# A change to a kernel

A Trainium2 kernel in raw Bass. Each change is traced through the code before it is run; then its result is given, and at the end why.

## The inputs

From the reference program:

~~~python
D_MODEL = 1024
BATCH = 1
SEQ = 1024
DEPTH = 1
CHUNK = 64
Q_BLOCK = 128
MLA_HEADS = 8
QK_NOPE_DIM = 64
QK_ROPE_DIM = 32
QK_HEAD_DIM = QK_NOPE_DIM + QK_ROPE_DIM
V_HEAD_DIM = 64
Q_LORA_RANK = 256
KV_LORA_RANK = 128
ROPE_THETA = 10000.0
CONV_WIDTH = D_MODEL // 2
CONV_KERNEL = 31
N_BRANCHES = 2
N_GROUPS = 4
EXPERTS_PER_GROUP = 8
N_EXPERTS = N_GROUPS * EXPERTS_PER_GROUP
TOP_K_IN_GROUP = 2
EXPERT_FF = 256
EPS = 1e-6
IN_SIZES = (Q_LORA_RANK, KV_LORA_RANK, QK_ROPE_DIM, 2 * CONV_WIDTH, N_BRANCHES * D_MODEL)
IN_COLS = sum(IN_SIZES)
IN_SPLITS = tuple(int(v) for v in np.cumsum(IN_SIZES)[:-1])
kernel_name = "hybrid_mla_conformer_hiermoe_block"
~~~

The reference program's inputs, by name, type and shape:

~~~text
x: float32 [1, 1024, 1024]
positions: int32 [1, 1024]
g_mix: float32 [1, 1024]
w_in: float32 [1, 1024, 3488]
g_q_lora: float32 [1, 256]
w_uq: float32 [1, 256, 768]
g_kv_lora: float32 [1, 128]
w_ukv: float32 [1, 128, 1024]
g_qk_q: float32 [1, 96]
g_qk_k: float32 [1, 96]
w_o_mla: float32 [1, 512, 1024]
w_dw: float32 [1, 31, 512]
b_dw: float32 [1, 512]
g_conv_ln: float32 [1, 512]
b_conv_ln: float32 [1, 512]
w_conv_out: float32 [1, 512, 1024]
b_gates: float32 [1, 2048]
w_out: float32 [1, 1024, 1024]
g_ffn: float32 [1, 1024]
w_group_router: float32 [1, 1024, 4]
b_group_router: float32 [1, 4]
w_expert_router: float32 [1, 1024, 32]
b_expert_router: float32 [1, 32]
w_e_gate: float32 [1, 32, 1024, 256]
w_e_up: float32 [1, 32, 1024, 256]
w_e_down: float32 [1, 32, 256, 1024]
~~~

## The kernel

This version passes the check below. Parts that the changes do not touch are left out, as marked.

~~~python
import concourse.bass as bass
from concourse import mybir
from contextlib import ExitStack
F32 = mybir.dt.float32
F32R = mybir.dt.float32r
BF16 = mybir.dt.bfloat16
I32 = mybir.dt.int32
U32 = mybir.dt.uint32
ALU = mybir.AluOpType
ACT = mybir.ActivationFunctionType
AX = mybir.AxisListType
P = 128
D = 1024
T = 1024
NTILE = T // P
KD = D // P
# ... lines 17 to 25 left out
NG, EPG, FF = 4, 8, 256
NE = NG * EPG
# ... lines 28 to 31 left out
MAXB = 2 * T // P + NE
SLOTS = 4
NBT = MAXB + SLOTS
# ... lines 35 to 40 left out
def build(nc, x, positions, g_mix, w_in, g_q_lora, w_uq, g_kv_lora, w_ukv, g_qk_q, g_qk_k,
# ... lines 42 to 44 left out
    K = 1024
    base = (nc.sbuf_base + 127) // 128 * 128
    at = {"top": base}
    def place(name, shape, dt, offset):
        return nc.alloc_sbuf_tensor_at(name, shape, dt, offset=offset)
# ... lines 50 to 54 left out
    def small(name, shape, dt=F32):
        n = 2 if dt == BF16 else 4
        for s in shape[1:]:
            n *= s
        return place(name, shape, dt, room(n))
    R1 = room(64 * K)
    R2 = room(64 * K)
    R3 = room(32 * K)
    R6 = room(24 * K)
# ... lines 64 to 82 left out
    pr = place("pr", [P, 2, T], F32, R1 + 48 * K)
    pT = place("pT", [P, 2, T], F32, R1 + 56 * K)
    wuq = place("wuq", [P, 2, HEADS * QK], F32, R6)
    On = place("On", [P, HEADS * VD], F32, R6 + 6 * K)
    wukv = place("wukv", [P, HEADS * (NOPE + VD)], F32, R6 + 8 * K)
    qn = place("qn", [P, HEADS, QK], F32, R6 + 12 * K)
    kn = place("kn", [P, HEADS, QK], F32, R6 + 15 * K)
    sq2 = place("sq2", [P, HEADS, QK], F32, R6 + 18 * K)
    tmpr = place("tmpr", [P, HEADS, ROPE], F32, R6 + 21 * K)
    qdT = place("qdT", [P, 3, P], F32, R6 + 22 * K)
    lnt = [place(f"lnt{c}", [P, T], F32, o) for c, o in enumerate((QTO, QTO + 4 * K, R3 + 16 * K, R3 + 20 * K))]
    lnr = place("lnr", [P, T], F32, R3 + 25 * K)
    aT = [place("aT_hi", [P, 8, T], F32R, R1), place("aT_lo", [P, 8, T], F32R, R1 + 32 * K)]
    wout = place("wout", [P, KD, D], F32, R3)
    x1 = place("x1", [P, NTILE, D], F32, R1)
    xb = place("xb", [P, 2, D], F32, R1 + 32 * K)
    h2 = place("h2", [P, 2, D], F32, R1 + 40 * K)
    h2T = place("h2T", [P, 2, KD, P], F32, R1 + 48 * K)
    sq7 = place("sq7", [P, D], F32, R1 + 56 * K)
    gffb = place("gffb", [P, D], F32, R1 + 60 * K)
    WO = (R2, R2 + 24 * K, R1 + 32 * K, R6)
    wgu = [place(f"wgu{i}", [P, KD, 2 * FF], F32, o) for i, o in enumerate(WO)]
    wed = [place(f"wed{i}", [P, 2, D], F32, o + 16 * K) for i, o in enumerate(WO)]
# ... lines 106 to 116 stand in the diff
    mrow = small("mrow", [1, 2, P], BF16)
    before = small("before", [P, P], BF16)
    ones_b = small("ones_b", [P, P], BF16)
    one_row = small("one_row", [1, P])
    vecs = place("vecs", [48, P], F32, R6 + 14 * K)
# ... lines 122 to 124 left out
    dwr = place("dwr", [TAPS * NC, P], F32, R6 + 14 * K + 512)
    dwc = small("dwc", [P, TAPS * NC])
    posi = place("posi", [NTILE, P], I32, R6 + 15 * K)
    posf = place("posf", [NTILE, P], F32, R6 + 15 * K + 512)
# ... lines 129 to 131 left out
    ang = place("ang", [P, NTILE, HALF], F32, R2 + 36 * K)
    turns = place("turns", [P, NTILE, HALF], F32, R2 + 36 * K + 512)
    sincos = small("sincos", [P, 2, NTILE, HALF])
    krr = small("krr", [P, NTILE, ROPE])
    krt = place("krt", [P, NTILE, ROPE], F32, R3 + 29 * K)
# ... lines 137 to 144 left out
    wr = place("wr", [P, KD, NG + NE], F32, R6)
    br = place("br", [1, NG + NE], F32, R6 + 2 * K)
    lg = place("lg", [P, NTILE, NG], F32, R6 + 3 * K)
    le = place("le", [P, NTILE, NE], F32, R6 + 4 * K)
    pen = place("pen", [P, NTILE, NG], F32, R6 + 5 * K)
    tg = place("tg", [P, NTILE, NG], F32, R6 + 5 * K + 512)
    oh = [place(f"oh{i}", [P, NTILE, NE], F32, R3 + 12 * K + i * K) for i in range(2)]
    te = place("te", [P, NTILE, NE], F32, R3 + 14 * K)
    ab = small("ab", [P, NTILE, NE], BF16)
    s8 = [small(f"s8_{i}", [P, NTILE]) for i in range(6)]
    wt = small("wt", [P, 2, NTILE])
    pre = place("pre", [P, NTILE + 1, NE], F32, R3 + 17 * K)
    nb = small("nb", [P, NE])
    incl = small("incl", [P, NE])
    b128 = small("b128", [P, NE])
    rank = place("rank", [P, NTILE, NE], F32, R3 + 15 * K)
# ... lines 161 to 174 stand in the diff
    bexp_f = small("bexp_f", [1, NBT])
# ... lines 176 to 182 stand in the diff
    rcol = [small(f"rcol{i}", [P, 1], I32) for i in range(2)]
    eps = small("eps", [P, 1])
    mhalf = small("mhalf", [P, 2, HEADS])
# ... lines 186 to 194 stand in the diff
    ctx = ExitStack()
    with ctx:
        ctx.enter_context(nc.allow_non_contiguous_dma(reason="small per-channel vectors"))
        def sem(name):
            return ctx.enter_context(nc.semaphore(name))
# ... lines 200 to 206 stand in the diff
        h2_out = [sem("h2_out0"), sem("h2_out1")]
        consts, ident_ok = sem("consts"), sem("ident_ok")
        vec_t, vec_c = sem("vec_t"), sem("vec_c")
        dch, ach, pch = sem("dve_chain"), sem("act_chain"), sem("pool_chain")
        s_ss, s_rs, s_xn, s_xt, s_hp, s_hi, s_lo = [sem(n) for n in
            ("sumsq", "rstd", "x_scaled", "x_transposed", "h_product", "h_hi", "h_lo")]
        dn_hi, dn_lo, dn_ps, dn_ev = [sem(n) for n in ("wdn_hi_ok", "wdn_lo_ok", "down_ps", "down_sb")]
        u_hi, u_lo, u_mm, u_ev = [sem(n) for n in ("unit_hi", "unit_lo", "unit_mm", "unit_ev")]
        u_sg = sem("glu_sigmoid")
        down_rs, head_ss, head_rs = sem("down_rstd"), sem("head_ss"), sem("head_rstd")
        conv_done = sem("conv_done")
        ss3_ok, qd_ok, sin_in, sin_ok, tab_ok = [sem(n) for n in ("ss3_ok", "qd_ok", "sin_in", "sin_ok", "tab_ok")]
        ln_mu, ln_d, ln_sq, ln_var, ln_sd, ln_y, ln_u = [sem(n) for n in ("ln_mu", "ln_d", "ln_sq", "ln_var", "ln_sd", "ln_y", "ln_u")]
        m_full, m_free = sem("misc_full"), sem("misc_free")
        qk_raw, qk_sq, qk_ok, qT_ok = [sem(n) for n in ("qk_raw", "qk_sq", "qk_ok", "qT_ok")]
        sc_ok, mx_ok, ex_ok, pt_ok, pt_a, pt_d, pv_ok = [sem(n) for n in
            ("scores", "row_max", "probs", "probs_T_ps", "probs_T_a", "probs_T_d", "pv")]
        on_ok = sem("attn_norm")
        sp_hi, sp_lo = sem("branch_hi"), sem("branch_lo")
        yab, yab_used, mg_ok = sem("branches_ps"), sem("branches_used"), sem("merged")
# ... lines 227 to 233 stand in the diff
        hg_in = [sem("hg_in0"), sem("hg_in1")]
        hgt_ps, hgt_ok, gu_ps, sil_ok, mid_ok, mt_ps, mt_ok, y_ps, y_a, y_d_ok = [sem(n) for n in
# ... lines 236 to 244 stand in the diff
        wo_v = w_o_mla[0].rearrange("(k p) c -> p k c", p=P)
        wco_v = w_conv_out[0].rearrange("(k p) c -> p k c", p=P)
        def unit_col(u):
            if u < GLU_UNITS:
                return DOWN + (CW if u % 2 == 0 else 0) + (u // 2) * P
# ... lines 250 to 264 left out
        def _(sp):
            sp.dma_start(xs[:, 0, :], x_v[0]).then_inc(x_in[0], 16)
            for row, src, n in ((V_GM, g_mix, 8), (V_BG, b_gates, 16), (V_BD, b_dw, 4),
                                (V_GL, g_conv_ln, 4), (V_BL, b_conv_ln, 4), (V_GQ, g_q_lora, 2),
                                (V_GK, g_kv_lora, 1)):
                sp.dma_start(vecs[row:row + n, :], src[0].rearrange("(a p) -> a p", p=P)).then_inc(small_in, 16)
            for row, src in ((V_NQ, g_qk_q), (V_NK, g_qk_k)):
                for half in range(2):
                    sp.dma_start(vecs[row:row + 1, half * NOPE:(half + 1) * NOPE], src[:, 0:NOPE]).then_inc(small_in, 16)
            sp.dma_start(dwr[:, :], w_dw[0].rearrange("t (c p) -> (t c) p", p=P)).then_inc(small_in, 16)
            sp.dma_start(posi[:, :], positions[0].rearrange("(a p) -> a p", p=P)).then_inc(small_in, 16)
            for j in range(1, NTILE):
                sp.dma_start(xs[:, j, :], x_v[j]).then_inc(x_in[j], 16)
# ... lines 278 to 285 stand in the diff
                if u >= 2:
                    sp.wait_ge(u_hi, u - 1)
                    sp.wait_ge(u_lo, u - 1)
                sp.dma_start(ws_raw[:, u % 2, :, :], win_v[:, :, unit_col(u):unit_col(u) + P]).then_inc(ws_in[u % 2], 16)
            sp.wait_ge(u_hi, IN_UNITS)
            sp.wait_ge(u_lo, IN_UNITS)
            sp.dma_start(wuq[:, :, :], w_uq[0].rearrange("(k p) c -> p k c", p=P)).then_inc(uq_in, 16)
            sp.wait_ge(u_mm, IN_UNITS - 1)
            sp.dma_start(wukv[:, :], w_ukv[0]).then_inc(uq_in, 16)
# ... lines 295 to 308 left out
            sp.dma_start(wr[:, :, NG:NG + NE], w_expert_router[0].rearrange("(k p) c -> p k c", p=P)).then_inc(gff_in, 16)
            sp.dma_start(br[:, 0:NG], b_group_router).then_inc(gff_in, 16)
            sp.dma_start(br[:, NG:NG + NE], b_expert_router).then_inc(gff_in, 16)
# ... lines 312 to 320 left out
            sp.wait_ge(route_ok, 1)
            ntrip = sp.value_load(ntrip_i[0:1, 0:1], min_val=2, max_val=MAXB // SLOTS)
            def load_expert(b, e, used):
                if used is not None:
                    sp.wait_ge(gu_ps, used)
                sp.dma_start(wgu[b][:, :, 0:FF], w_e_gate[0][bass.ds(e, 1), :, :].rearrange("e (k p) f -> p (e k) f", p=P)).then_inc(w_in0[b], 16)
                sp.dma_start(wgu[b][:, :, FF:2 * FF], w_e_up[0][bass.ds(e, 1), :, :].rearrange("e (k p) f -> p (e k) f", p=P)).then_inc(w_in0[b], 16)
                if used is not None:
# ... lines 329 to 337 stand in the diff
                    e = sp.value_load(bexp[0:1, bass.ds(i * SLOTS + (q + SLOTS), 1)], min_val=0, max_val=NE - 1)
# ... lines 339 to 354 stand in the diff
            n = [0]
            def link(ins):
# ... lines 357 to 363 stand in the diff
            g.memset(mean_w[:, :], 1.0 / CW)
            g.memset(tick_a[:, :], 0.0)
            g.memset(eps[:, :], EPS)
            g.memset(mhalf[:, :, :], -0.5)
            g.memset(tick_p[:, :], 0.0)
# ... lines 369 to 374 stand in the diff
                            pattern=[[-1, P]], channel_multiplier=1)
# ... lines 376 to 386 stand in the diff
                return g.tensor_tensor(dst, dst, power, ALU.pow)
            for j in range(NTILE):
                pool.wait_ge(s_ss, j + 1)
                rstd(rs1[:, j:j + 1], ss1[:, j:j + 1], D, mhalf[:, 0, 0:1]).then_inc(s_rs, 1)
            pool.wait_ge(ss3_ok, NTILE)
            for c, width in enumerate((QL, KVL)):
                rstd(ss3[:, c, :], ss3[:, c, :], width, mhalf[:, 0, :]).then_inc(down_rs, 1)
            for t in range(NTILE):
                pool.wait_ge(head_ss, 2 * t + 1)
                link(rstd(ssh[:, 0, :], ssh[:, 0, :], QK, mhalf[:, 0, :]))
                link(g.tensor_tensor(qn[:, :, :], qn[:, :, :], ssh[:, 0, :].unsqueeze(2).broadcast_to([P, HEADS, QK]), ALU.mult))
# ... lines 398 to 400 left out
                g.tensor_tensor(tmpr[:, :, 0:HALF], rot[:, :, HALF:ROPE], rtab[:, 1, t:t + 1, 0:HALF].broadcast_to([P, HEADS, HALF]), ALU.mult)
                link(g.tensor_tensor(tmpr[:, :, HALF:ROPE], rot[:, :, 0:HALF], rtab[:, 1, t:t + 1, HALF:ROPE].broadcast_to([P, HEADS, HALF]), ALU.mult))
                link(g.tensor_tensor(rot, rot, rtab[:, 0, t:t + 1, :].broadcast_to([P, HEADS, ROPE]), ALU.mult))
                g.tensor_tensor(rot, rot, tmpr[:, :, :], ALU.add).then_inc(qk_ok, 1)
                pool.wait_ge(head_ss, 2 * t + 2)
                link(rstd(ssh[:, 1, :], ssh[:, 1, :], QK, mhalf[:, 0, :]))
                g.tensor_tensor(kn[:, :, 0:NOPE], kn[:, :, 0:NOPE], ssh[:, 1, :].unsqueeze(2).broadcast_to([P, HEADS, NOPE]), ALU.mult)
                g.tensor_tensor(kn[:, :, NOPE:QK], krr[:, t:t + 1, :].broadcast_to([P, HEADS, ROPE]),
                                ssh[:, 1, :].unsqueeze(2).broadcast_to([P, HEADS, ROPE]), ALU.mult).then_inc(qk_ok, 1)
# ... lines 410 to 428 stand in the diff
                g.indirect_dma_start(out=hg[b][:, :], out_offset=None, in_=h2_d,
                                     in_offset=bass.IndirectOffsetOnAxis(ap=icol[b][:, 0:1].bitcast(U32), axis=0),
                                     bounds_check=T - 1, oob_is_err=False).then_inc(hg_in[b], 16)
            def scatter(b, count):
                pool.wait_ge(y_a, count + 1)
                pool.sem_inc(pch, 1)
                pool.wait_ge(y_d_ok, count + 1)
                pool.sem_inc(pch, 1)
                g.indirect_dma_start(out=y_d, out_offset=bass.IndirectOffsetOnAxis(ap=rcol[b][:, 0:1].bitcast(U32), axis=0),
                                     in_=yb[b][:, :], in_offset=None,
                                     bounds_check=2 * T - 1, oob_is_err=False).then_inc(y_out[b], 16)
            pool.wait_ge(hg_zero, 2)
            gather(0, 1)
            with pool.Fori(0, ntrip) as i:
                for q in range(SLOTS):
                    gather((q + 1) % 2, i * SLOTS + (q + 2))
                    scatter(q % 2, i * SLOTS + (q + 1))
            for b in range(2):
                pool.wait_ge(y_out[b], ntrip * (8 * SLOTS) + 16)
                pool.sem_inc(y_all, 1)
        @block.scalar
        def _(act):
# ... lines 451 to 466 left out
            act.wait_ge(wdn_in, 16)
            act.wait_ge(s_ss, NTILE)
            a.activation(wdn[0][:, :, :], wdn_raw[:, :, :], ACT.Copy).then_inc(dn_hi, 1)
            for j in range(NTILE):
                act.wait_ge(dn_ps, j + 1)
                a.activation(qd[:, j, :], pb[:, j % 2, 0:DOWN], ACT.Copy).then_inc(dn_ev, 1)
# ... lines 473 to 579 left out
            def half_two(j):
# ... lines 581 to 583 left out
                a.activation(h2T[:, j % 2, :, :], banks(4, 2).rearrange("p (k t) -> p k t", k=KD), ACT.Copy).then_inc(h2t_ok, 1)
            for j in range(NTILE):
# ... lines 586 to 588 left out
                a.activation(sq7[:, :], x1[:, j, :], ACT.Square, accum_out=ss1[:, j:j + 1]).then_inc(ss7, 1)
# ... lines 590 to 592 left out
            for k in range(2):
# ... lines 594 to 596 left out
                else:
                    a.activation(s8[3][:, :], s8[3][:, :], ACT.Exp).then_inc(r_exp, 1)
            act.wait_ge(route_ok, 1)
            ntrip = act.value_load(ntrip_i[0:1, 0:1], min_val=2, max_val=MAXB // SLOTS)
            with act.Fori(0, ntrip) as i:
# ... lines 602 to 608 stand in the diff
        @block.vector
        def _(dve):
            v = nc.vector
            n = [0]
            def link(ins):
# ... lines 614 to 620 stand in the diff
            dve.wait_ge(vec_t, 1)
            v.tensor_copy(vcol[:, 0:NV], pb[:, 6, 0:NV])
            v.tensor_copy(dwc[:, :], pb[:, 6, 64:64 + TAPS * NC])
            link(v.tensor_copy(posc[:, :], pb[:, 6, 256:256 + NTILE]))
            v.memset(vcol[NOPE:P, V_NQ:V_NQ + 2], 1.0)
            v.tensor_scalar(vcol[0:NOPE, V_NQ:V_NQ + 1], vcol[0:NOPE, V_NQ:V_NQ + 1], QK ** -0.5, None, ALU.mult)
            for j in range(NTILE):
# ... lines 628 to 631 left out
                v.tensor_tensor(hp[:, j % 2, :, :], banks(2 * (j % 2), 2).rearrange("p (k t) -> p k t", k=KD),
                                vcol[:, V_GM:V_GM + KD].unsqueeze(2).broadcast_to([P, KD, P]), ALU.mult).then_inc(s_hp, 1)
                dve.wait_ge(s_hi, j + 1)
                v.tensor_tensor(hT[1][:, :, j * P:(j + 1) * P], hp[:, j % 2, :, :],
                                hT[0][:, :, j * P:(j + 1) * P].bitcast(F32), ALU.subtract).then_inc(s_lo, 1)
            dve.wait_ge(dn_hi, 1)
            v.tensor_tensor(wdn[1][:, :, :], wdn_raw[:, :, :], wdn[0][:, :, :].bitcast(F32), ALU.subtract).then_inc(dn_lo, 1)
            def unit_lo(u):
# ... lines 640 to 642 left out
                v.tensor_tensor(ws[1][:, u % 2, :, :], ws_raw[:, u % 2, :, :], ws[0][:, u % 2, :, :].bitcast(F32), ALU.subtract).then_inc(u_lo, 1)
# ... lines 644 to 675 left out
            def rotary_tables():
# ... lines 677 to 690 left out
                v.tensor_tensor(krr[:, :, HALF:ROPE], krr[:, :, HALF:ROPE], krt[:, :, HALF:ROPE], ALU.add).then_inc(tab_ok, 1)
# ... lines 692 to 694 left out
            for u in range(IN_UNITS):
                if u == 0:
                    dve.wait_ge(down_rs, 2)
                    v.tensor_tensor(qd[:, :, 0:QL], qd[:, :, 0:QL], ss3[:, 0, :].unsqueeze(2).broadcast_to([P, NTILE, QL]), ALU.mult)
                    v.tensor_tensor(qd[:, :, QL:QL + KVL], qd[:, :, QL:QL + KVL], ss3[:, 1, :].unsqueeze(2).broadcast_to([P, NTILE, KVL]), ALU.mult).then_inc(qd_ok, 1)
# ... lines 700 to 717 left out
                if u == LN_UNIT:
                    dve.wait_ge(ln_mu, 1)
                    for c in range(NC):
                        v.tensor_tensor(cv[:, c, :], cv[:, c, :], banks(0, 2), ALU.subtract).then_inc(ln_d, 1)
# ... lines 722 to 728 left out
            def misc(kind, t):
                s = at_stage[kind, t]
                M = pb[:, 7, :]
                if kind == "qdT":
                    dve.wait_ge(m_full, s + 1)
                    v.tensor_tensor(qdT[:, :, :], M[:, 0:3 * P].rearrange("p (c t) -> p c t", c=3),
                                    vcol[:, V_GQ:V_GQ + 3].unsqueeze(2).broadcast_to([P, 3, P]), ALU.mult).then_inc(m_free, 1)
                if kind == "q1":
                    dve.wait_ge(qk_sq, 2 * t + 1)
                    v.reduce_sum(ssh[:, 0, :], sq2[:, :, :], axis=AX.X).then_inc(head_ss, 1)
                if kind == "kv1":
                    dve.wait_ge(qk_sq, 2 * t + 2)
                    link(v.reduce_sum(ssh[:, 1, :], sq2[:, :, 0:NOPE], axis=AX.X))
                    v.tensor_scalar(ssh[:, 1, :], ssh[:, 1, :], ss3[:, 2, t:t + 1], None, ALU.add).then_inc(head_ss, 1)
# ... lines 743 to 747 left out
            def rowmax(n):
# ... lines 749 to 752 left out
                v.tensor_reduce(out=nmax[:, n % 2:n % 2 + 1], in_=banks(2 * (n % 2), 2)[:, 0:(j + 1) * P],
                                axis=AX.X, op=ALU.max, negate=True).then_inc(mx_ok, 1)
# ... lines 755 to 758 left out
            for m in range(NTILE * HEADS):
# ... lines 760 to 770 left out
                if h + 1 == HEADS:
# ... lines 772 to 776 left out
                    v.tensor_tensor(On[:, :].rearrange("p (h c) -> p h c", h=HEADS), pb[:, 6, :].rearrange("p (h c) -> p h c", h=HEADS),
                                    rinv[:, :].unsqueeze(2).broadcast_to([P, HEADS, VD]), ALU.mult).then_inc(on_ok, 1)
            for c in range(2):
                dve.wait_ge(sp_hi, c + 1)
                v.tensor_tensor(aT[1][:, 4 + 2 * c:6 + 2 * c, :], cv[:, 2 * c:2 * c + 2, :], aT[0][:, 4 + 2 * c:6 + 2 * c, :].bitcast(F32), ALU.subtract).then_inc(sp_lo, 1)
            for c in range(2):
                dve.wait_ge(sp_hi, c + 3)
                v.tensor_tensor(aT[1][:, 2 * c:2 * c + 2, :], attnT[:, 2 * c:2 * c + 2, :], aT[0][:, 2 * c:2 * c + 2, :].bitcast(F32), ALU.subtract).then_inc(sp_lo, 1)
            unit_lo(IN_UNITS)
            unit_lo(IN_UNITS + 1)
            for c in range(OUT_UNITS):
                dve.wait_ge(u_mm, IN_UNITS + c + 1)
                v.tensor_tensor(gates[:, c, :], gates[:, c, :], banks(4 * (c % 2), 2), ALU.mult)
                v.tensor_tensor(gates[:, KD + c, :], gates[:, KD + c, :], banks(4 * (c % 2) + 2, 2), ALU.mult).then_inc(yab_used, 1)
                dve.wait_ge(yab_used, c + 1)
                v.tensor_tensor(gates[:, c, :], gates[:, c, :], gates[:, KD + c, :], ALU.add).then_inc(mg_ok, 1)
# ... lines 793 to 795 left out
            for j in range(NTILE):
                dve.wait_ge(x1_ps, j + 1)
                dve.wait_ge(xb_in[j % 2], 16 * (j // 2 + 1))
                v.tensor_tensor(x1[:, j, :], xb[:, j % 2, :], banks(2 * (j % 2), 2), ALU.add).then_inc(x1_ok, 1)
# ... lines 800 to 804 left out
                v.scalar_tensor_tensor(out=h2[:, j % 2, :], in0=x1[:, j, :], scalar=rs1[:, j:j + 1], in1=gffb[:, :], op0=ALU.mult, op1=ALU.mult).then_inc(h2_ok, 1)
                if j >= 1:
                    dve.wait_ge(lg_ps, j)
                    v.tensor_copy(lg[:, j - 1, :], pb[:, 6, 0:NG])
                    v.tensor_copy(le[:, j - 1, :], pb[:, 6, NG:NG + NE]).then_inc(lg_ok, 1)
            dve.wait_ge(lg_ps, NTILE)
            v.tensor_copy(lg[:, NTILE - 1, :], pb[:, 6, 0:NG])
            link(v.tensor_copy(le[:, NTILE - 1, :], pb[:, 6, NG:NG + NE]))
            def bc(t, n):
                return t.unsqueeze(2).broadcast_to([P, NTILE, n])
            def row(t, n):
                return t.unsqueeze(1).broadcast_to([P, NTILE, n])
            link(v.reduce_max(s8[0][:, :], lg[:, :, :], axis=AX.X))
            link(v.tensor_tensor(tg[:, :, :], lg[:, :, :], bc(s8[0][:, :], NG), ALU.subtract))
            link(v.scalar_tensor_tensor(out=pen[:, :, :], in0=tg[:, :, :], scalar=0.0, in1=row(down4[:, :], NG), op0=ALU.is_ge, op1=ALU.mult))
            v.reduce_max(s8[1][:, :], pen[:, :, :], axis=AX.X).then_inc(r_in, 1)
            dve.wait_ge(r_in, 1)
            link(v.tensor_tensor(pen[:, :, :], pen[:, :, :], bc(s8[1][:, :], NG), ALU.is_equal))
            link(v.tensor_scalar(pen[:, :, :], pen[:, :, :], -1.0, -MASKED, ALU.add, ALU.mult))
            grp = le[:, :, :].rearrange("p j (g e) -> p (j g) e", g=NG)
            link(v.tensor_tensor(grp, grp, pen[:, :, :].rearrange("p j g -> p (j g)").unsqueeze(2).broadcast_to([P, NTILE * NG, EPG]), ALU.add))
            for c in range(2):
                m = s8[1 + c]
                link(v.reduce_max(m[:, :], le[:, :, :], axis=AX.X))
                link(v.tensor_tensor(te[:, :, :], le[:, :, :], bc(m[:, :], NE), ALU.is_ge))
                link(v.tensor_tensor(te[:, :, :], te[:, :, :], row(down32[:, :], NE), ALU.mult))
                link(v.reduce_max(s8[0][:, :], te[:, :, :], axis=AX.X))
                link(v.tensor_tensor(oh[c][:, :, :], te[:, :, :], bc(s8[0][:, :], NE), ALU.is_equal))
                if c == 0:
# ... lines 834 to 880 stand in the diff
            gathered_T(0, 1)
            with dve.Fori(0, ntrip) as i:
                for q in range(SLOTS):
# ... lines 884 to 903 stand in the diff
            def three(out, w, m, start, stop):
                t_.matmul(out, w(0), m(0), start=start, stop=False)
# ... lines 906 to 912 stand in the diff
            t_.transpose(pb[:, 6, 64:64 + TAPS * NC], dwr[:, :], ident[0:TAPS * NC, 0:TAPS * NC])
            t_.transpose(pb[:, 6, 256:256 + NTILE], posf[:, :], ident[0:NTILE, 0:NTILE]).then_inc(vec_t, 1)
            for j in range(NTILE):
                pe.wait_ge(s_xn, j + 1)
                if j >= 2:
                    pe.wait_ge(s_hp, j - 1)
                for k in range(KD):
                    i = t_.transpose(banks(2 * (j % 2), 2)[:, k * P:(k + 1) * P], xn[:, j % 2, k * P:(k + 1) * P], ident[:, :])
# ... lines 921 to 923 left out
            for j in range(NTILE):
# ... lines 925 to 927 left out
                for k in range(KD):
                    i = three(pb[:, j % 2, 0:DOWN], lambda s: hT[s][:, k, j * P:(j + 1) * P], lambda s: wdn[s][:, k, :], k == 0, k == KD - 1)
# ... lines 930 to 951 left out
            def misc(kind, t):
# ... lines 953 to 960 left out
                if kind in ("q0", "q1"):
                    pe.wait_ge(uq_in, 32)
# ... lines 963 to 968 left out
                if kind in ("qT0", "qT1", "kT0", "kT1"):
                    src = qn if kind[0] == "q" else kn
                    pe.wait_ge(qk_ok, 2 * t + (1 if kind[0] == "q" else 2))
# ... lines 972 to 979 left out
            def scores(n):
# ... lines 981 to 990 left out
                t_.matmul(S[:, w - P:w], mrow[0:1, 0, :], mrow[0:1, 1, :], start=False, stop=True).then_inc(sc_ok, 1)
# ... lines 992 to 1044 left out
            def router(j):
# ... lines 1046 to 1048 left out
                for k in range(KD):
                    i = t_.transpose(banks(4, 2)[:, k * P:(k + 1) * P], h2[:, j % 2, k * P:(k + 1) * P], ident[:, :])
# ... lines 1051 to 1054 left out
                for k in range(KD):
                    t_.matmul(pb[:, 6, 0:NG + NE], h2T[:, j % 2, k, :], wr[:, k, :], start=(k == 0), stop=False)
                t_.matmul(pb[:, 6, 0:NG + NE], one_row[0:1, :], br[0:1, :], start=False, stop=True).then_inc(lg_ps, 1)
            for j in range(NTILE):
                if j >= 2:
                    pe.wait_ge(x1_ok, j - 1)
                for f in range(2):
                    for k in range(KD):
                        i = t_.matmul(pb[:, 2 * (j % 2) + f, :], gates[:, k, j * P:(j + 1) * P], wout[:, k, f * 512:(f + 1) * 512], start=(k == 0), stop=(k == KD - 1))
                i.then_inc(x1_ps, 1)
                if j >= 1:
                    router(j - 1)
            router(NTILE - 1)
            pe.wait_ge(a_ok, 1)
# ... lines 1069 to 1074 stand in the diff
            ntrip = pe.value_load(ntrip_i[0:1, 0:1], min_val=2, max_val=MAXB // SLOTS)
            def gather_T(b, gathers):
                pe.wait_ge(hg_in[b], gathers)
# ... lines 1078 to 1098 stand in the diff
                    for h in range(2):
                        for f in range(2):
                            m = t_.matmul(pb[:, 4 + h, :], midT[:, f, :], wed[q][:, f, h * 512:(h + 1) * 512], start=(f == 0), stop=(f == 1))
                    m.then_inc(y_ps, 1)
_INS = ["x", "positions", "g_mix", "w_in", "g_q_lora", "w_uq", "g_kv_lora", "w_ukv", "g_qk_q", "g_qk_k",
        "w_o_mla", "w_dw", "b_dw", "g_conv_ln", "b_conv_ln", "w_conv_out", "b_gates", "w_out", "g_ffn",
        "w_group_router", "b_group_router", "w_expert_router", "b_expert_router",
        "w_e_gate", "w_e_up", "w_e_down"]
_OUTS = [((1, T, D), "float32")]
def kernel(**inputs):
# ... lines 1109 to 1113 left out
    for name in _INS:
        a = np.ascontiguousarray(inputs[name])
        arrays[f"in_{name}"] = a
        args.append(nc.dram_tensor(f"in_{name}", a.shape, mybir.dt.from_np(a.dtype), kind="ExternalInput").ap())
    for i, (shape, dtype) in enumerate(_OUTS):
        args.append(nc.dram_tensor(f"out_{i}", shape, mybir.dt.from_np(np.dtype(dtype)), kind="ExternalOutput").ap())
# ... lines 1120 to 1122 left out
~~~

## The check

Each version is built for the chip and then run in the instruction-level simulator with its race detector on. The run must end, and the outputs must be finite and agree with the reference within bounds. A version can fail by a data race, a semaphore race, a deadlock, NaN or inf, wrong values, a read of memory that it has not written, or a refusal by the build. The simulator fills memory that was never written with NaN and refuses most reads of bytes that still belong to an earlier tile.

## Change 1, to the kernel above

~~~diff
--- before.py
+++ after.py
@@ -106,11 +106,9 @@
     hg = [place(f"hg{i}", [P, D], F32, R2 + 48 * K + 4 * K * i) for i in range(2)]
     hgT = [place(f"hgT{i}", [P, KD, P], F32, R2 + 56 * K + 4 * K * i) for i in range(2)]
     yb = [place(f"yb{i}", [P, D], F32, R3 + 4 * K * i) for i in range(2)]
-    sil = place("sil", [P, FF], F32, R3 + 8 * K)
-    mid = place("mid", [P, FF], F32, R3 + 9 * K)
+    sil = place("sil", [P, 2, P], F32, R3 + 8 * K)
     midT = place("midT", [P, 2, P], F32, R3 + 10 * K)
-    yg = [place(f"yg{i}", [P, 2, D], F32, R2 + 8 * K * i) for i in range(2)]
-    ob = [place(f"ob{i}", [P, D], F32, R2 + 16 * K + 4 * K * i) for i in range(2)]
+    yg = [place(f"yg{j}", [P, 2, D], F32, R2 + 8 * K * j) for j in range(NTILE)]
     qd = small("qd", [P, NTILE, DOWN])
     ident = small("ident", [P, P])
     mean_w = small("mean_w", [P, P])
@@ -161,14 +159,19 @@
     cmp8 = place("cmp8", [P, NE, 8], F32, R3 + 16 * K)
     pos2 = small("pos2", [P, 2, NTILE])
     pidx = small("pidx", [P, 2, NTILE], I32)
-    phi = small("phi", [P, 2, NTILE], I32)
-    plo = small("plo", [P, 2, NTILE], I32)
-    tidx = small("tidx", [P, 2, NTILE], I32)
-    dst = small("dst", [P, 2, NTILE], I32)
+    phi_i = small("phi_i", [P, 2, NTILE], I32)
+    plo_i = small("plo_i", [P, 2, NTILE], I32)
+    phi = small("phi", [P, 2, NTILE])
+    plo = small("plo", [P, 2, NTILE])
+    yrow = small("yrow", [P, 2, NTILE])
+    iop = place("iop", [P, P], F32, R6 + 6 * K)
+    iob = place("iob", [P, NBT], F32, R6 + 6 * K + 512)
+    ohp = place("ohp", [P, 2 * NTILE, P], F32, R6 + 8 * K)
+    ohb = place("ohb", [P, 2 * NTILE, NBT], F32, R6 + 16 * K)
+    full = small("full", [1, NBT], I32)
     down4 = small("down4", [P, NG])
     down32 = small("down32", [P, NE])
     io8 = small("io8", [P, 8])
-    iob = small("iob", [1, NBT])
     io4 = small("io4", [1, MAXB // SLOTS])
     cmpb = place("cmpb", [1, NBT, NE], F32, R2 + 32 * K)
     cmp4 = small("cmp4", [1, MAXB // SLOTS])
@@ -176,7 +179,7 @@
     bexp = small("bexp", [1, NBT], I32)
     ntrip_f = small("ntrip_f", [1, 1])
     ntrip_i = small("ntrip_i", [1, 1], I32)
-    zer = small("zer", [P, NBT], I32)
+    one32 = small("one32", [P, NE])
     srow = small("srow", [P, NBT], I32)
     stok = small("stok", [P, NBT], I32)
     icol = [small(f"icol{i}", [P, 1], I32) for i in range(2)]
@@ -186,9 +189,7 @@
     tick_a, tick_d, tick_p = [small(f"tick_{e}", [1, 2]) for e in "adp"]
     h2_d = nc.dram_tensor("h2_rows", (T, D), F32, kind="Internal").ap()
     y_d = nc.dram_tensor("y_rows", (2 * T, D), F32, kind="Internal").ap()
-    first_d = nc.dram_tensor("first", (2, P), I32, kind="Internal").ap()
-    slot_d = nc.dram_tensor("slot_tab", (P * NBT, 1), I32, kind="Internal").ap()
-    slot_v = slot_d.rearrange("(p b) o -> p (b o)", p=P)
+    first_d = nc.dram_tensor("first", (2, P), F32, kind="Internal").ap()
     pb = nc.alloc_psum_tensor("pb", [P, 8, 512], F32)
     def banks(a, n):
         return pb[:, a:a + n, :].rearrange("p b f -> p (b f)")
@@ -200,7 +201,7 @@
         x_in = [sem(f"x_in{j}") for j in range(NTILE)]
         small_in = sem("small_in")
         late_in, gff_in = sem("late_in"), sem("gff_in")
-        wdn_in, uq_in, zero_in = sem("wdn_in"), sem("uq_in"), sem("zero_in")
+        wdn_in, uq_in = sem("wdn_in"), sem("uq_in")
         ws_in = [sem("ws_in0"), sem("ws_in1")]
         wout_in = sem("wout_in")
         xb_in = [sem("xb_in0"), sem("xb_in1")]
@@ -227,7 +228,7 @@
         x1_ps, x1_ok, ss7, rs7, h2_ok, h2t_ps, h2t_ok, lg_ps, lg_ok = [sem(n) for n in
             ("x1_ps", "x1_ok", "ss7", "rs7", "h2_ok", "h2T_ps", "h2T_ok", "logits_ps", "logits_ok")]
         r_in, r_exp, a_ok, rc_ps, route_ok = [sem(n) for n in ("r_in", "r_exp", "assign", "rank_ps", "route_ok")]
-        scat, stok_in = sem("slots_scattered"), sem("slots_in")
+        ohpb_ok, slot_ps, slot_ok, iota_ok = [sem(n) for n in ("slot_factors", "slot_ps", "slot_tab", "iota_ok")]
         w_in0 = [sem(f"wgu_in{i}") for i in range(SLOTS)]
         w_in1 = [sem(f"wed_in{i}") for i in range(SLOTS)]
         ic_ok, hg_zero = sem("index_col"), sem("hg_zero")
@@ -236,9 +237,10 @@
             ("hgT_ps", "hgT_ok", "gate_up", "silu", "mid", "midT_ps", "midT_ok", "y_ps", "y_sb_a", "y_sb_d")]
         y_out = [sem("y_out0"), sem("y_out1")]
         y_all = sem("y_all")
-        yg_in = [sem(f"yg_in{i}") for i in range(2)]
+        wt_ok, gu_zero = sem("token_weights"), sem("gate_up_zero")
+        yg_in = [sem(f"yg_in{j}") for j in range(NTILE)]
         ob_ok = sem("ob_ok")
-        o_out = [sem("o_out0"), sem("o_out1")]
+        o_out = sem("o_out")
         x_v = x[0].rearrange("(j p) d -> j p d", p=P)
         out_v = out[0].rearrange("(j p) d -> j p d", p=P)
         win_v = w_in[0].rearrange("(k p) c -> p k c", p=P)
@@ -278,8 +280,6 @@
             sp.dma_start(wdn_raw[:, :, :], win_v[:, :, 0:DOWN]).then_inc(wdn_in, 16)
             sp.dma_start(gqk[:, 0, :], g_qk_q[0].partition_broadcast(P)).then_inc(late_in, 16)
             sp.dma_start(gqk[:, 1, :], g_qk_k[0].partition_broadcast(P)).then_inc(late_in, 16)
-            sp.wait_ge(consts, 1)
-            sp.dma_start(slot_v, zer[:, :]).then_inc(zero_in, 16)
             sp.wait_ge(dn_hi, 1)
             sp.wait_ge(dn_lo, 1)
             for u in range(IN_UNITS):
@@ -329,9 +329,13 @@
                     sp.wait_ge(y_ps, used)
                 sp.dma_start(wed[b][:, :, :], w_e_down[0][bass.ds(e, 1), :, :].rearrange("e (k p) f -> p (e k) f", p=P)).then_inc(w_in1[b], 16)
             for q in range(SLOTS):
+                if q == 1:
+                    sp.wait_ge(hg_in[0], 16)
                 if q == 2:
                     for i in range(2):
                         sp.wait_ge(h2_out[i], 16 * NTILE // 2)
+                if q == 3:
+                    sp.wait_ge(wt_ok, 1)
                 load_expert(q, sp.value_load(bexp[0:1, q:q + 1], min_val=0, max_val=NE - 1), None)
             with sp.Fori(0, ntrip - 1) as i:
                 for q in range(SLOTS):
@@ -339,16 +343,12 @@
                     load_expert(q, e, i * SLOTS + (q + 1))
             sp.wait_ge(y_all, 2)
             y_v = y_d.rearrange("(j p c) d -> j p c d", p=P, c=2)
-            for j in range(NTILE + 1):
-                if j < NTILE:
-                    if j >= 2:
-                        sp.wait_ge(ob_ok, j - 1)
-                    sp.dma_start(yg[j % 2][:, :, :], y_v[j]).then_inc(yg_in[j % 2], 16)
-                if j >= 1:
-                    sp.wait_ge(ob_ok, j)
-                    sp.dma_start(out_v[j - 1], ob[(j - 1) % 2][:, :]).then_inc(o_out[(j - 1) % 2], 16)
-            for i in range(2):
-                sp.wait_ge(o_out[i], 16 * NTILE // 2)
+            for j in range(NTILE):
+                sp.dma_start(yg[j][:, :, :], y_v[j]).then_inc(yg_in[j], 16)
+            for j in range(NTILE):
+                sp.wait_ge(ob_ok, j + 1)
+                sp.dma_start(out_v[j], x1[:, j, :]).then_inc(o_out, 16)
+            sp.wait_ge(o_out, 16 * NTILE)
         @block.gpsimd
         def _(pool):
             g = nc.gpsimd
@@ -357,7 +357,6 @@
                 n[0] += 1
                 ins.then_inc(pch, 1)
                 pool.wait_ge(pch, n[0])
-            g.memset(zer[:, :], 2 * T).then_inc(consts, 1)
             link(g.memset(ident[:, :], 0.0))
             g.affine_select(out=ident[:, :], in_=ident[:, :], compare_op=ALU.not_equal, fill=1.0, base=0,
                             pattern=[[-1, P]], channel_multiplier=1).then_inc(ident_ok, 1)
@@ -369,6 +368,7 @@
             for f in range(HALF):
                 g.memset(invf[:, f:f + 1], float(THETA ** (-f / HALF)))
             g.memset(ones_b[:, :], 1.0)
+            g.memset(one32[:, :], 1.0)
             g.memset(one_row[:, :], 1.0)
             link(g.memset(before[:, :], 0.0))
             g.affine_select(out=before[:, :], in_=before[:, :], compare_op=ALU.is_ge, fill=1.0, base=0,
@@ -376,11 +376,10 @@
             link(g.memset(mrow[:, :, :], 0.0))
             g.memset(mrow[:, 0, 0:CHUNK], 1.0)
             g.memset(mrow[:, 1, CHUNK:P], MASKED)
-            g.iota(dst[:, :, :], pattern=[[1, 2], [2 * P, NTILE]], base=0, channel_multiplier=2)
+            g.iota(yrow[:, :, :], pattern=[[1, 2], [2 * P, NTILE]], base=-2 * T, channel_multiplier=2, allow_small_or_imprecise_dtypes=True)
             g.iota(down4[:, :], pattern=[[-1, NG]], base=NG, channel_multiplier=0, allow_small_or_imprecise_dtypes=True)
             g.iota(down32[:, :], pattern=[[-1, NE]], base=NE, channel_multiplier=0, allow_small_or_imprecise_dtypes=True)
             g.iota(io8[:, :], pattern=[[P, 8]], base=0, channel_multiplier=0, allow_small_or_imprecise_dtypes=True)
-            g.iota(iob[:, :], pattern=[[1, NBT]], base=0, channel_multiplier=0, allow_small_or_imprecise_dtypes=True)
             g.iota(io4[:, :], pattern=[[SLOTS, MAXB // SLOTS]], base=0, channel_multiplier=0, allow_small_or_imprecise_dtypes=True).then_inc(consts, 1)
             def rstd(dst, src, count, power):
                 link(g.tensor_scalar(dst, src, 1.0 / count, EPS, ALU.mult, ALU.add))
@@ -410,19 +409,17 @@
             for j in range(NTILE):
                 pool.wait_ge(ss7, j + 1)
                 rstd(rs1[:, j:j + 1], ss1[:, j:j + 1], D, mhalf[:, 0, 0:1]).then_inc(rs7, 1)
-            pool.wait_ge(route_ok, 1)
-            pool.wait_ge(zero_in, 16)
-            for c in range(2):
-                for j in range(NTILE):
-                    g.indirect_dma_start(out=slot_d, out_offset=bass.IndirectOffsetOnAxis(ap=tidx[:, c, j:j + 1].bitcast(U32), axis=0),
-                                         in_=dst[:, c, j:j + 1], in_offset=None).then_inc(scat, 16)
-            pool.wait_ge(scat, 16 * 2 * NTILE)
-            pool.dma_start(srow[:, :], slot_v).then_inc(stok_in, 16)
-            ntrip = pool.value_load(ntrip_i[0:1, 0:1], min_val=2, max_val=MAXB // SLOTS)
+            g.iota(iop[:, :], pattern=[[1, P]], base=0, channel_multiplier=0, allow_small_or_imprecise_dtypes=True)
+            g.iota(iob[:, :], pattern=[[1, NBT]], base=0, channel_multiplier=0, allow_small_or_imprecise_dtypes=True).then_inc(iota_ok, 1)
+            pool.wait_ge(a_ok, 1)
+            for b in range(2):
+                g.memset(hg[b][:, :], 0.0).then_inc(hg_zero, 1)
+            for b in range(2):
+                pool.dma_start(first_d[b:b + 1, :].rearrange("a p -> p a"), ident[:, 0:1]).then_inc(y_out[b], 16)
             for i in range(2):
                 pool.wait_ge(h2_out[i], 16 * NTILE // 2)
-            for b in range(2):
-                pool.dma_start(first_d[b:b + 1, :].rearrange("a p -> p a"), zer[:, 0:1]).then_inc(y_out[b], 16)
+            pool.wait_ge(route_ok, 1)
+            ntrip = pool.value_load(ntrip_i[0:1, 0:1], min_val=2, max_val=MAXB // SLOTS)
             def gather(b, count):
                 pool.wait_ge(ic_ok, count)
                 pool.sem_inc(pch, 1)
@@ -602,7 +599,7 @@
                 for q in range(SLOTS):
                     nth = i * SLOTS + (q + 1)
                     act.wait_ge(gu_ps, nth)
-                    a.activation(sil[:, :], pb[:, 2, 0:FF], ACT.Silu).then_inc(sil_ok, 1)
+                    a.activation(sil[:, :, :], pb[:, 2, 0:FF].rearrange("p (f t) -> p f t", f=2), ACT.Silu).then_inc(sil_ok, 1)
                     act.wait_ge(y_ps, nth)
                     act.wait_ge(y_out[q % 2], i * (8 * SLOTS) + 16 * (q // 2 + 1))
                     a.activation(yb[q % 2][:, 0:512], pb[:, 4, :], ACT.Copy).then_inc(y_a, 1)
@@ -614,7 +611,7 @@
                 n[0] += 1
                 ins.then_inc(dch, 1)
                 dve.wait_ge(dch, n[0])
-            dve.wait_ge(consts, 2)
+            dve.wait_ge(consts, 1)
             dve.wait_ge(small_in, 16 * 13)
             link(v.tensor_copy(posf[:, :], posi[:, :]))
             v.tensor_copy(posf[:, :], posf[:, :]).then_inc(vec_c, 1)
@@ -834,47 +831,57 @@
                     link(v.scalar_tensor_tensor(out=le[:, :, :], in0=oh[0][:, :, :], scalar=2 * MASKED, in1=le[:, :, :], op0=ALU.mult, op1=ALU.add))
             v.tensor_tensor(ab[:, :, :], oh[0][:, :, :], oh[1][:, :, :], ALU.add).then_inc(a_ok, 1)
             v.tensor_tensor(s8[3][:, :], s8[2][:, :], s8[1][:, :], ALU.subtract).then_inc(r_in, 1)
+            dve.wait_ge(rc_ps, 1)
+            v.memset(pre[:, 0, :], 0.0)
+            link(v.tensor_copy(pre[:, 1:NTILE + 1, :], pb[:, 0, NE * NTILE:2 * NE * NTILE].rearrange("p (j e) -> p j e", j=NTILE)))
+            for j in range(1, NTILE):
+                link(v.tensor_tensor(pre[:, j + 1, :], pre[:, j + 1, :], pre[:, j, :], ALU.add))
+            link(v.tensor_tensor(cmp8[:, :, :], pre[:, NTILE, :].unsqueeze(2).broadcast_to([P, NE, 8]), io8[:, :].unsqueeze(1).broadcast_to([P, NE, 8]), ALU.is_gt))
+            link(v.reduce_sum(nb[:, :], cmp8[:, :, :], axis=AX.X))
+            link(v.tensor_tensor_scan(incl[:, :], one32[:, :], nb[:, :], 0.0, ALU.mult, ALU.add))
+            dve.wait_ge(iota_ok, 1)
+            link(v.tensor_tensor(cmpb[:, :, :], incl[0:1, :].unsqueeze(1).broadcast_to([1, NBT, NE]), iob[0:1, :].unsqueeze(2).broadcast_to([1, NBT, NE]), ALU.is_le))
+            v.tensor_scalar(cmp4[:, :], io4[:, :], incl[0:1, NE - 1:NE], None, ALU.is_lt)
+            link(v.reduce_sum(bexp_f[:, :], cmpb[:, :, :], axis=AX.X))
+            v.tensor_scalar(bexp[:, :], bexp_f[:, :], float(NE - 1), None, ALU.min)
+            link(v.reduce_sum(ntrip_f[:, :], cmp4[:, :], axis=AX.X))
+            v.tensor_copy(ntrip_i[:, :], ntrip_f[:, :]).then_inc(route_ok, 1)
+            v.tensor_tensor(rank[:, :, :], pb[:, 0, 0:NE * NTILE].rearrange("p (j e) -> p j e", j=NTILE), pre[:, 0:NTILE, :], ALU.add)
+            link(v.tensor_tensor(b128[:, :], incl[:, :], nb[:, :], ALU.subtract))
+            link(v.scalar_tensor_tensor(out=rank[:, :, :], in0=row(b128[:, :], NE), scalar=float(P), in1=rank[:, :, :], op0=ALU.mult, op1=ALU.add))
+            for c in range(2):
+                link(v.tensor_tensor(oh[c][:, :, :], oh[c][:, :, :], rank[:, :, :], ALU.mult))
+            for c in range(2):
+                i = v.reduce_sum(pos2[:, c, :], oh[c][:, :, :], axis=AX.X)
+            link(i)
+            link(v.tensor_copy(pidx[:, :, :], pos2[:, :, :]))
+            v.tensor_single_scalar(phi_i[:, :, :], pidx[:, :, :], 7, op=ALU.logical_shift_right)
+            link(v.tensor_single_scalar(plo_i[:, :, :], pidx[:, :, :], P - 1, op=ALU.bitwise_and))
+            v.tensor_copy(phi[:, :, :], phi_i[:, :, :])
+            link(v.tensor_copy(plo[:, :, :], plo_i[:, :, :]))
+            def flat(t):
+                return t.rearrange("p c j -> p (c j)").unsqueeze(2)
+            def count(t, n):
+                return t.unsqueeze(1).broadcast_to([P, 2 * NTILE, n])
+            link(v.tensor_tensor(ohb[:, :, :], flat(phi[:, :, :]).broadcast_to([P, 2 * NTILE, NBT]), count(iob[:, :], NBT), ALU.is_equal))
+            v.tensor_tensor(ohb[:, :, :], ohb[:, :, :], flat(yrow[:, :, :]).broadcast_to([P, 2 * NTILE, NBT]), ALU.mult)
+            v.tensor_tensor(ohp[:, :, :], flat(plo[:, :, :]).broadcast_to([P, 2 * NTILE, P]), count(iop[:, :], P), ALU.is_equal).then_inc(ohpb_ok, 1)
+            dve.wait_ge(slot_ps, 1)
+            link(v.tensor_scalar(srow[:, :], pb[:, 6, 0:NBT], float(2 * T), None, ALU.add))
+            link(v.tensor_single_scalar(stok[:, :], srow[:, :], 1, op=ALU.logical_shift_right))
+            v.tensor_scalar(icol[0][:, :], stok[:, 0:1], 0.0, None, ALU.add).then_inc(ic_ok, 1)
+            v.tensor_scalar(full[:, :], srow[P // 2:P // 2 + 1, :], float(2 * T), None, ALU.is_lt).then_inc(slot_ok, 1)
             dve.wait_ge(r_exp, 1)
             link(v.reduce_sum(s8[4][:, :], tg[:, :, :], axis=AX.X))
             dve.wait_ge(r_exp, 2)
             link(v.tensor_scalar(s8[5][:, :], s8[3][:, :], 1.0, None, ALU.add))
             link(v.tensor_tensor(s8[4][:, :], s8[4][:, :], s8[5][:, :], ALU.mult))
             link(v.reciprocal(wt[:, 0, :], s8[4][:, :]))
-            link(v.tensor_tensor(wt[:, 1, :], wt[:, 0, :], s8[3][:, :], ALU.mult))
-            dve.wait_ge(rc_ps, 1)
-            v.memset(pre[:, 0, :], 0.0)
-            link(v.tensor_copy(pre[:, 1:NTILE + 1, :], pb[:, 0, NE * NTILE:2 * NE * NTILE].rearrange("p (j e) -> p j e", j=NTILE)))
-            for j in range(1, NTILE):
-                link(v.tensor_tensor(pre[:, j + 1, :], pre[:, j + 1, :], pre[:, j, :], ALU.add))
-            link(v.tensor_tensor(rank[:, :, :], pb[:, 0, 0:NE * NTILE].rearrange("p (j e) -> p j e", j=NTILE), pre[:, 0:NTILE, :], ALU.add))
-            link(v.tensor_tensor(cmp8[:, :, :], pre[:, NTILE, :].unsqueeze(2).broadcast_to([P, NE, 8]), io8[:, :].unsqueeze(1).broadcast_to([P, NE, 8]), ALU.is_gt))
-            link(v.reduce_sum(nb[:, :], cmp8[:, :, :], axis=AX.X))
-            link(v.memset(b128[:, :], 1.0))
-            link(v.tensor_tensor_scan(incl[:, :], b128[:, :], nb[:, :], 0.0, ALU.mult, ALU.add))
-            link(v.tensor_tensor(b128[:, :], incl[:, :], nb[:, :], ALU.subtract))
-            link(v.scalar_tensor_tensor(out=rank[:, :, :], in0=row(b128[:, :], NE), scalar=float(P), in1=rank[:, :, :], op0=ALU.mult, op1=ALU.add))
-            for c in range(2):
-                link(v.tensor_tensor(te[:, :, :], oh[c][:, :, :], rank[:, :, :], ALU.mult))
-                link(v.reduce_sum(pos2[:, c, :], te[:, :, :], axis=AX.X))
-            link(v.tensor_copy(pidx[:, :, :], pos2[:, :, :]))
-            v.tensor_single_scalar(phi[:, :, :], pidx[:, :, :], 7, op=ALU.logical_shift_right)
-            link(v.tensor_single_scalar(plo[:, :, :], pidx[:, :, :], P - 1, op=ALU.bitwise_and))
-            link(v.scalar_tensor_tensor(out=tidx[:, :, :], in0=plo[:, :, :], scalar=float(NBT), in1=phi[:, :, :], op0=ALU.mult, op1=ALU.add))
-            link(v.tensor_tensor(cmpb[:, :, :], incl[0:1, :].unsqueeze(1).broadcast_to([1, NBT, NE]), iob[:, :].unsqueeze(2).broadcast_to([1, NBT, NE]), ALU.is_le))
-            link(v.reduce_sum(bexp_f[:, :], cmpb[:, :, :], axis=AX.X))
-            link(v.tensor_scalar(bexp[:, :], bexp_f[:, :], float(NE - 1), None, ALU.min))
-            link(v.tensor_scalar(cmp4[:, :], io4[:, :], incl[0:1, NE - 1:NE], None, ALU.is_lt))
-            link(v.reduce_sum(ntrip_f[:, :], cmp4[:, :], axis=AX.X))
-            v.tensor_copy(ntrip_i[:, :], ntrip_f[:, :]).then_inc(route_ok, 1)
-            dve.wait_ge(route_ok, 1)
+            v.tensor_tensor(wt[:, 1, :], wt[:, 0, :], s8[3][:, :], ALU.mult).then_inc(wt_ok, 1)
+            v.memset(pb[:, 2, :], 0.0).then_inc(gu_zero, 1)
             ntrip = dve.value_load(ntrip_i[0:1, 0:1], min_val=2, max_val=MAXB // SLOTS)
-            dve.wait_ge(stok_in, 16)
-            link(v.tensor_single_scalar(stok[:, :], srow[:, :], 1, op=ALU.logical_shift_right))
             def index_col(b, col):
                 v.tensor_scalar(icol[b][:, :], stok[:, bass.ds(col, 1)], 0.0, None, ALU.add).then_inc(ic_ok, 1)
-            v.tensor_copy(icol[0][:, :], stok[:, 0:1]).then_inc(ic_ok, 1)
-            for b in range(2):
-                v.memset(hg[b][:, :], 0.0).then_inc(hg_zero, 1)
             def gathered_T(b, count):
                 dve.wait_ge(hgt_ps, count)
                 v.tensor_copy(hgT[b][:, :, :], banks(0, 2).rearrange("p (k t) -> p k t", k=KD)).then_inc(hgt_ok, 1)
@@ -884,20 +891,17 @@
                     b, nth = q % 2, i * SLOTS + (q + 1)
                     index_col(1 - b, nth)
                     dve.wait_ge(sil_ok, nth)
-                    v.tensor_tensor(mid[:, :], sil[:, :], pb[:, 2, FF:2 * FF], ALU.mult).then_inc(mid_ok, 1)
-                    dve.wait_ge(mt_ps, nth)
-                    v.tensor_copy(midT[:, :, :], pb[:, 3, 0:FF].rearrange("p (f t) -> p f t", f=2)).then_inc(mt_ok, 1)
+                    v.tensor_tensor(midT[:, :, :], sil[:, :, :], pb[:, 2, FF:2 * FF].rearrange("p (f t) -> p f t", f=2), ALU.mult).then_inc(mid_ok, 1)
                     gathered_T(1 - b, i * SLOTS + (q + 2))
                     dve.wait_ge(y_ps, nth)
                     dve.wait_ge(y_out[b], i * (8 * SLOTS) + 16 * (q // 2 + 1))
                     v.tensor_scalar(rcol[b][:, :], srow[:, bass.ds(i * SLOTS + q, 1)], 0.0, None, ALU.add)
                     v.tensor_copy(yb[b][:, 512:1024], pb[:, 5, :]).then_inc(y_d_ok, 1)
-            for j in range(NTILE):
-                dve.wait_ge(yg_in[j % 2], 16 * (j // 2 + 1))
-                if j >= 2:
-                    dve.wait_ge(o_out[j % 2], 16 * (j // 2))
-                link(v.scalar_tensor_tensor(out=ob[j % 2][:, :], in0=yg[j % 2][:, 0, :], scalar=wt[:, 0, j:j + 1], in1=x1[:, j, :], op0=ALU.mult, op1=ALU.add))
-                v.scalar_tensor_tensor(out=ob[j % 2][:, :], in0=yg[j % 2][:, 1, :], scalar=wt[:, 1, j:j + 1], in1=ob[j % 2][:, :], op0=ALU.mult, op1=ALU.add).then_inc(ob_ok, 1)
+            dve.wait_ge(wt_ok, 1)
+            for j in range(NTILE):
+                dve.wait_ge(yg_in[j], 16)
+                link(v.scalar_tensor_tensor(out=x1[:, j, :], in0=yg[j][:, 0, :], scalar=wt[:, 0, j:j + 1], in1=x1[:, j, :], op0=ALU.mult, op1=ALU.add))
+                v.scalar_tensor_tensor(out=x1[:, j, :], in0=yg[j][:, 1, :], scalar=wt[:, 1, j:j + 1], in1=x1[:, j, :], op0=ALU.mult, op1=ALU.add).then_inc(ob_ok, 1)
         @block.tensor
         def _(pe):
             t_ = nc.tensor
@@ -906,7 +910,7 @@
                 t_.matmul(out, w(0), m(1), start=False, stop=False)
                 return t_.matmul(out, w(1), m(0), start=False, stop=stop)
             pe.wait_ge(ident_ok, 1)
-            pe.wait_ge(consts, 2)
+            pe.wait_ge(consts, 1)
             pe.wait_ge(small_in, 16 * 13)
             pe.wait_ge(vec_c, 1)
             t_.transpose(pb[:, 6, 0:NV], vecs[0:NV, :], ident[0:NV, 0:NV])
@@ -1069,6 +1073,10 @@
             A = ab[:, :, :].rearrange("p j e -> p (j e)")
             t_.matmul(pb[:, 0, 0:NE * NTILE], before[:, :], A, start=True, stop=True)
             t_.matmul(pb[:, 0, NE * NTILE:2 * NE * NTILE], ones_b[:, :], A, start=True, stop=True).then_inc(rc_ps, 1)
+            pe.wait_ge(ohpb_ok, 1)
+            for m in range(2 * NTILE):
+                i = t_.matmul(pb[:, 6, 0:NBT], ohp[:, m, :], ohb[:, m, :], start=(m == 0), stop=(m == 2 * NTILE - 1))
+            i.then_inc(slot_ps, 1)
             pe.wait_ge(route_ok, 1)
             pe.sem_inc(y_a, 1)
             pe.sem_inc(y_d_ok, 1)
@@ -1078,21 +1086,26 @@
                 for k in range(KD):
                     i = t_.transpose(banks(0, 2)[:, k * P:(k + 1) * P], hg[b][:, k * P:(k + 1) * P], ident[:, :])
                 i.then_inc(hgt_ps, 1)
+            def gate_up(q, b, half):
+                for c in range(2 * FF // P):
+                    o = c * P + half * P // 2
+                    for k in range(KD):
+                        m = t_.matmul(pb[:, 2, o:o + P // 2], wgu[q][:, k, c * P:(c + 1) * P], hgT[b][:, k, half * P // 2:(half + 1) * P // 2], start=(k == 0), stop=(k == KD - 1))
+                return m
             gather_T(0, 16)
+            pe.wait_ge(slot_ok, 1)
+            pe.wait_ge(gu_zero, 1)
             with pe.Fori(0, ntrip) as i:
                 for q in range(SLOTS):
                     b, nth = q % 2, i * SLOTS + (q + 1)
+                    both = pe.value_load(full[0:1, bass.ds(i * SLOTS + q, 1)], min_val=0, max_val=1)
                     pe.wait_ge(w_in0[q], i * 32 + 32)
                     pe.wait_ge(hgt_ok, nth)
-                    for k in range(KD):
-                        m = t_.matmul(pb[:, 2, :], hgT[b][:, k, :], wgu[q][:, k, :], start=(k == 0), stop=(k == KD - 1))
-                    m.then_inc(gu_ps, 1)
+                    with pe.If(both > 0):
+                        gate_up(q, b, 1)
+                    gate_up(q, b, 0).then_inc(gu_ps, 1)
                     gather_T(1 - b, i * (8 * SLOTS) + 16 * ((q + 1) // 2 + 1))
                     pe.wait_ge(mid_ok, nth)
-                    for f in range(2):
-                        m = t_.transpose(pb[:, 3, f * P:(f + 1) * P], mid[:, f * P:(f + 1) * P], ident[:, :])
-                    m.then_inc(mt_ps, 1)
-                    pe.wait_ge(mt_ok, nth)
                     pe.wait_ge(w_in1[q], i * 16 + 16)
                     pe.wait_ge(y_a, nth)
                     pe.wait_ge(y_d_ok, nth)
~~~

### Trace

1. The hunks, in order.
 - Buffers: `mid` and `ob` are removed, `sil` becomes [P,2,P], and `yg` becomes eight 8 KiB tiles over R2.
 - Slot tables: `phi_i`, `plo_i`, `phi`, `plo`, `yrow` and `full` are new. `iop`, `iob`, `ohp`, `ohb` go into R6. `zer`, `tidx`, `dst` go; `one32` is new. `slot_d` goes, `first_d` becomes F32.
 - Semaphores: `zero_in`, `scat`, `stok_in` out; `ohpb_ok`, `slot_ps`, `slot_ok`, `iota_ok`, `wt_ok`, `gu_zero`, eight `yg_in` and one `o_out` in.
 - SP: no zeroing DMA, new waits at q=1 and q=3, new tail.
 - Pool: `consts` gets one increment, `hg` is zeroed here, no slot scatter.
 - ACT: `sil` view only.
 - DVE: routing reordered, one-hot factors, bank 2 zeroed, `midT` written directly, sums in `x1`.
 - PE: slot matmul into bank 6, transposed gate/up with `pe.If`, no mid transpose.

2. Space. MAXB = 16+32 = 48, NBT = 52. Small tiles: `tidx`, `dst`, `zer`, small `iob` leave (64+64+208+208 = 544 bytes); `phi_i`/`plo_i` take the old places of `phi`/`plo`; F32 `phi`, `plo`, `yrow`, plus `full` and `one32` add 192+208+128 = 528. No growth before padding. In R6, `iop` ends at 6.5K, `iob` at 6K+720 B, `ohp` is 16·128·4 = 8192 bytes (8K to 16K), `ohb` 16·52·4 = 3328 (16K to 19.25K), inside 24K and clear of `wr`, `br`, `lg`, `le`, `pen`, `tg`, all below 6K.

3. Does Pool's iota into R6+6K meet `On`? It follows `pool.wait_ge(ss7, j + 1)` for j=7, which needs x1 tile 7, hence the out projection, which comes after attention. Closed. `iota_ok` rides the second iota. Each Q7 core handles its instructions in turn and completion needs all eight, so `iop` is covered too.

4. `consts`: the memset of `zer` carried one increment and is gone; the io4 iota carries the other. DVE and PE now wait for 1. That iota follows `one32` and `yrow`. Whether ACT waits on `consts` lies in left-out lines; no printed line asks for 2.

5. DVE routing. `one32` times state plus `nb` is the former scan. `cmp4` is unlinked, but its reader follows the linked `bexp_f` reduction, a later instruction of the same FIFO engine. The Trainium skill (VectorE) warns that DRAIN does not make a same-engine read-after-write safe and names a semaphore or one intervening op as the cure. `rank` add, linked `b128`, then `rank` again: the link stands between. `ohb` equality is linked before its in-place multiply; `pos2`, `pidx`, `phi_i`/`plo_i`, `phi`/`plo` all end in links before use. `bexp` is followed by linked `ntrip_f` and then the increment of `route_ok`. Is the DVE load of `ntrip_i` without `route_ok` bare? Dozens of links follow that copy. Closed.

6. Slot arithmetic. `yrow` = c + 256j + 2p − 2048 = row − 2T, never zero. Position x gives plo = x & 127 and phi = x >> 7 ≤ 47. The sum over 16 matmuls of `ohp[:, m, :]`ᵀ `ohb[:, m, :]` puts row − 2T at [plo, phi], one term per used slot; adding 2048 gives the row, and empty slots give 2048, whose shift is 1024, above `bounds_check=T - 1`. Small integers are exact. `flat` orders (c j) alike for all three tables.

7. Banks for this part. PE reaches bank 6 after `ohpb_ok`, hence after DVE's linked `le` copy. DVE reads it after `slot_ps`. The `rank` read of bank 0 now comes after `route_ok`: can `gather_T(0, 16)` overwrite it? PE first passes `pe.wait_ge(ohpb_ok, 1)`, signalled after that read. Closed.

8. Startup cycle? SP at q=1 waits `hg_in[0]` ≥ 16. Gather 0 needs `ic_ok` 1, from DVE after `slot_ps`, from PE after `ohpb_ok`, from DVE after `iota_ok`; Pool issues the iota before waiting `a_ok`. None needs SP's weights. `wt_ok` needs `r_exp`, which ACT gives before waiting `route_ok`. No cycle. The next gather into `hg[0]` needs `ic_ok` 3, after block 0's `y_ps`, so the 16 cannot be met by another gather.

9. `wgu[3]` and `wed[3]` overwrite all of R6. `sp.wait_ge(wt_ok, 1)` follows the last `tg` read and `slot_ps`, after which PE no longer reads `ohp` or `ohb`. `cmpb` at R2+32K to 38.5K lies under `wgu[1]`; its reduction precedes `route_ok`. `hg` is zeroed after `a_ok`, when x1 is complete, and gather waits `hg_zero` 2.

10. Transposed gate/up. Output is [128 ff, 64 tokens] at o = 128c + 64·half; the four c fill gate chunks at 0 and 128, up chunks at 256 and 384. `sil` and the up half view as [P,2,P], so `midT[:, f, t]` is ff = 128f + p, matching `wed` `(k p)`. Do eight `start` flags in one bank destroy results? The Trainium skill (PSUM) says `first_mm` clears bits, not data, and each k chain closes before the next starts. Safe.

11. Skipped half. `full` is 1 when slot 64 holds a row. Ranks fill a block from 0, so 0 means slots 64 to 127 are empty. Their bank 2 columns then hold older finite values, or zeros from `v.memset(pb[:, 2, :], 0.0)`, which PE awaits through `gu_zero`. The resulting y rows have srow 2048, beyond `2 * T - 1`, and are dropped. Half 0 comes last with `gu_ps`, outside the `If`, so the count is 1 either way. `full` is read after `slot_ok`; largest index 47.

12. Loop by hand. nth=1: PE gate_up, gather_T, wait `mid_ok` 1; ACT sil; DVE waits `sil_ok` before touching bank 2, so ACT and DVE do not collide there. nth=5: PE rewrites bank 2 after `mid_ok` 4, ACT rewrites `sil` after `gu_ps` 5, DVE rewrites `midT` after having waited `y_ps` 4. Bank 3 is unused now, and `mt_ps`/`mt_ok` lose both sides. `hgT[1-b]` is rewritten after transposes issued behind its earlier matmuls.

13. Tail. `yg` covers `hg`, `hgT` and weights 0 and 1. `y_all` needs the last `y_d_ok`, behind `gathered_T` and `y_ps`, so every hg, hgT and weight read is over. y_out: 16 from the `first_d` DMA plus 32 per trip, as awaited; `ident` was written long before. Each `yg_in[j]` has one DMA. The first x1 sum is linked before the second; `ob_ok` j+1 releases the store; `o_out` reaches 128.

14. Forecast. The riskiest access is the read of bank 2's skipped half; `gu_zero` and the dropped rows close it. The residual doubts are the unprinted `consts` waits and `pe.If` itself. No fault is found in the printed lines, so a pass is expected.

Verdict before the run: it passes the check (chance of passing: 84 in 100).

### Result

The version passed the check.

## Why change 1 passed

A near version failed with a data race:

~~~text
RaceCondition: Single-core race (core 0)
WRITE(wgu3_99) without proper synchronization with prior op READ(tg_154) which is DVE instruction #533, but this WRITE is only synchronized with DVE instructions through #532. The current op is SDMA packets on HWDGE queue of SP (qSPDynamicHW) engines 0,1,2,3,4,5,6,7,8,9,10,11,12,13,14,15 (#98 on engine 0).
Prior Instruction I-3065 : DVE TensorReduce wait:S[r_exp]>=1 out=[dt.float32@s8_4_163_set:[[8, 128], [1, 8]]] in=[dt.float32@tg_154_set:[[32, 128], [4, 8], [1, 4]]] op=AluOpType.add axis=AxisListType.X  update:S[dve_chain]++1
[cut]
~~~

From that version to this one:

~~~diff
--- before.py
+++ after.py
@@ -336,5 +336,5 @@
                         sp.wait_ge(h2_out[i], 16 * NTILE // 2)
                 if q == 3:
-                    sp.wait_ge(slot_ok, 1)
+                    sp.wait_ge(wt_ok, 1)
                 load_expert(q, sp.value_load(bexp[0:1, q:q + 1], min_val=0, max_val=NE - 1), None)
             with sp.Fori(0, ntrip - 1) as i:
@@ -1102,5 +1102,5 @@
                     pe.wait_ge(w_in0[q], i * 32 + 32)
                     pe.wait_ge(hgt_ok, nth)
-                    with pe.Fori(0, both):
+                    with pe.If(both > 0):
                         gate_up(q, b, 1)
                     gate_up(q, b, 0).then_inc(gu_ps, 1)
~~~

The most fragile place shown is the reuse of R6. `WO = (R2, R2 + 24 * K, R1 + 32 * K, R6)` puts `wgu[3]` at R6 to R6+16K. `tg`, at R6+5K+512 and 128 bytes long per partition, lies inside it.

This change moves `link(v.reduce_sum(s8[4][:, :], tg[:, :, :], axis=AX.X))` behind the routing work, so it now stands after the `full` instruction that increments `slot_ok`. A load of expert slot 3 released by `slot_ok` therefore has no order with that read.

The near version waited `sp.wait_ge(slot_ok, 1)`. Its message names WRITE(wgu3_99) against READ(tg_154), DVE instruction #533, with DVE synchronized only through #532. That #532 is the `full` instruction is likely, because it is the printed DVE instruction just before the reduce.

In the passing version `sp.wait_ge(wt_ok, 1)` waits on the last weight product, which comes after linked DVE instructions that start with the `tg` reduce. It also comes after `dve.wait_ge(slot_ps, 1)`, so PE has finished with `ohp` and `ohb`, which `wgu[3]` and `wed[3]` cover.

The deciding rule comes from the message: a DMA write issued by SP needs a wait that covers every earlier read of its bytes by a compute engine. The simulator pass settles nothing about the chip.

The trace in hindsight. The forecast was right. Step 9 decided it: `sp.wait_ge(wt_ok, 1)` follows the last `tg` read and `slot_ps`, and the near run shows that the wait is needed.

One number is false. Step 5 says "Dozens of links follow that copy"; from the `ntrip_i` copy to the DVE `value_load` there are fifteen links, which still order the load.

Step 14 ranked the skipped half of bank 2 as the riskiest access, while the near run broke at R6.

Its two open doubts, the unprinted `consts` waits and `pe.If`, are settled for the simulator by the pass. Step 4 rested on left-out lines for ACT. Behaviour on the chip: not run.

To carry over. When a change moves a read behind the semaphore that releases a DMA into shared bytes, list every tile under the DMA's destination, here all of R6. Check that the awaited increment comes after the last read of each one.
